# A change to a kernel

A Trainium2 kernel in Tile for eight cores. Each change is traced through the code before it is run; then its result is given, and at the end why.

## The reference

~~~python
import math
import jax, jax.numpy as jnp
from jax import lax
import numpy as np
D_MODEL = 1024
BATCH = 1
SEQ = 2048
DEPTH = 1
MIX_WIDTH = D_MODEL
GLA_WIDTH = MIX_WIDTH // 2
GLA_HEADS = 4
GLA_DV = GLA_WIDTH // GLA_HEADS
GLA_DK = GLA_DV // 2
GLA_KEY_WIDTH = GLA_HEADS * GLA_DK
GATE_RANK = 16
GATE_TAU = 16.0
CHUNK = 64
FNET_WIDTH = MIX_WIDTH - GLA_WIDTH
FNET_GROUPS = 4
FNET_GDIM = FNET_WIDTH // FNET_GROUPS
LN_EPS = 1e-5
RMS_EPS = 1e-6
DEEPNORM_ALPHA = (2.0 * DEPTH) ** 0.25
DEEPNORM_BETA = (8.0 * DEPTH) ** -0.25
_SPLITS = [GLA_KEY_WIDTH,
           GLA_KEY_WIDTH,
           GLA_WIDTH,
           GATE_RANK,
           GATE_RANK,
           GLA_WIDTH,
           FNET_WIDTH,
           FNET_WIDTH]
IN_WIDTH = sum(_SPLITS)
_OFFSETS = list(np.cumsum(_SPLITS)[:-1])
kernel_name = "hybrid_gla_fnet_deepnorm_encoder"
def _gla_chunked(q, k, v, log_a):
    B, S, H, DK = q.shape
    DV = v.shape[-1]
    n = S // CHUNK
    def to_chunks(t):
        return t.reshape(B, n, CHUNK, H, t.shape[-1]).transpose(1, 0, 3, 2, 4)
    qc, kc, vc, gc = (to_chunks(t) for t in (q, k, v, log_a))
    bc = jnp.cumsum(gc, axis=3)
    mask = jnp.tril(jnp.ones((CHUNK, CHUNK), dtype=bool))[:, :, None]
    def step(state, inp):
        qi, ki, vi, bi = inp
        b_last = bi[:, :, -1:, :]
        diff = bi[:, :, :, None, :] - bi[:, :, None, :, :]
        decay = jnp.exp(jnp.where(mask, diff, -jnp.inf))
        scores = jnp.einsum('bhid,bhjd,bhijd->bhij', qi, ki, decay)
        o = (jnp.einsum('bhij,bhjv->bhiv', scores, vi)
             + jnp.einsum('bhid,bhdv->bhiv', qi * jnp.exp(bi), state))
        k_dec = ki * jnp.exp(b_last - bi)
        state = (jnp.exp(b_last)[:, :, 0, :, None] * state
                 + jnp.einsum('bhjd,bhjv->bhdv', k_dec, vi))
        return state, o
    state0 = jnp.zeros((B, H, DK, DV), jnp.float32)
    _, o = lax.scan(step, state0, (qc, kc, vc, bc))
    return o.transpose(1, 0, 3, 2, 4).reshape(B, S, H, DV)
def _layernorm(x, g, b):
    xf = x.astype(jnp.float32)
    mu = jnp.mean(xf, axis=-1, keepdims=True)
    var = jnp.mean(jnp.square(xf - mu), axis=-1, keepdims=True)
    y = (xf - mu) * lax.rsqrt(var + LN_EPS) * g.astype(jnp.float32) + b.astype(jnp.float32)
    return y.astype(x.dtype)
def setup_float32(seed: int = 0) -> dict:
    key = jax.random.key(0)
    ks = jax.random.split(key, 12)
    x = jax.random.normal(ks[0], (BATCH, SEQ, D_MODEL), jnp.float32)
    w_in = jax.random.normal(ks[1], (DEPTH, D_MODEL, IN_WIDTH), jnp.float32) * D_MODEL ** -0.5
    v0, v1 = 2 * GLA_KEY_WIDTH, 2 * GLA_KEY_WIDTH + GLA_WIDTH
    w_in = w_in.at[:, :, v0:v1].multiply(DEEPNORM_BETA)
    w_gate_up_fwd = jax.random.normal(ks[2], (DEPTH, GATE_RANK, GLA_KEY_WIDTH), jnp.float32) * GATE_RANK ** -0.5
    b_gate_fwd = jax.random.normal(ks[3], (DEPTH, GLA_KEY_WIDTH), jnp.float32) * 0.1
    w_gate_up_bwd = jax.random.normal(ks[4], (DEPTH, GATE_RANK, GLA_KEY_WIDTH), jnp.float32) * GATE_RANK ** -0.5
    b_gate_bwd = jax.random.normal(ks[5], (DEPTH, GLA_KEY_WIDTH), jnp.float32) * 0.1
    gla_norm_g = 1.0 + 0.02 * jax.random.normal(ks[6], (DEPTH, GLA_WIDTH), jnp.float32)
    w_fnet = jax.random.normal(ks[7], (DEPTH, FNET_GROUPS, FNET_GDIM, FNET_GDIM), jnp.float32) * FNET_GDIM ** -0.5
    w_out = jax.random.normal(ks[8], (DEPTH, MIX_WIDTH, D_MODEL), jnp.float32) * (MIX_WIDTH ** -0.5 * DEEPNORM_BETA)
    ln_g = 1.0 + 0.02 * jax.random.normal(ks[9], (DEPTH, D_MODEL), jnp.float32)
    ln_b = 0.02 * jax.random.normal(ks[10], (DEPTH, D_MODEL), jnp.float32)
    return {"x": x, "w_in": w_in, "w_gate_up_fwd": w_gate_up_fwd, "b_gate_fwd": b_gate_fwd,
            "w_gate_up_bwd": w_gate_up_bwd, "b_gate_bwd": b_gate_bwd, "gla_norm_g": gla_norm_g,
            "w_fnet": w_fnet, "w_out": w_out, "ln_g": ln_g, "ln_b": ln_b}
def reference_float32(x, w_in, w_gate_up_fwd, b_gate_fwd, w_gate_up_bwd, b_gate_bwd, gla_norm_g,
              w_fnet, w_out, ln_g, ln_b):
    B, S, _ = x.shape
    f32 = jnp.float32
    for l in range(DEPTH):
        proj = jnp.einsum('bsd,de->bse', x, w_in[l])
        q, k, v, gf_lr, gb_lr, z_gla, u, z_fnet = jnp.split(proj, _OFFSETS, axis=-1)
        qh = (q.astype(f32) * (GLA_DK ** -0.5)).reshape(B, S, GLA_HEADS, GLA_DK)
        kh = k.astype(f32).reshape(B, S, GLA_HEADS, GLA_DK)
        vh = v.astype(f32).reshape(B, S, GLA_HEADS, GLA_DV)
        log_af = jax.nn.log_sigmoid(
            jnp.einsum('bsr,rk->bsk', gf_lr.astype(f32), w_gate_up_fwd[l].astype(f32))
            + b_gate_fwd[l].astype(f32)) / GATE_TAU
        log_ab = jax.nn.log_sigmoid(
            jnp.einsum('bsr,rk->bsk', gb_lr.astype(f32), w_gate_up_bwd[l].astype(f32))
            + b_gate_bwd[l].astype(f32)) / GATE_TAU
        log_af = log_af.reshape(B, S, GLA_HEADS, GLA_DK)
        log_ab = log_ab.reshape(B, S, GLA_HEADS, GLA_DK)
        o_fwd = _gla_chunked(qh, kh, vh, log_af)
        flip = lambda t: jnp.flip(t, axis=1)
        o_bwd = flip(_gla_chunked(flip(qh), flip(kh), flip(vh), flip(log_ab)))
        o = o_fwd + o_bwd
        o = o * lax.rsqrt(jnp.mean(jnp.square(o), axis=-1, keepdims=True) + RMS_EPS)
        o = o.reshape(B, S, GLA_WIDTH) * gla_norm_g[l].astype(f32)
        y_gla = o * jax.nn.silu(z_gla.astype(f32))
        ug = u.astype(f32).reshape(B, S, FNET_GROUPS, FNET_GDIM)
        uf = jnp.fft.fft2(ug, axes=(1, 3), norm='ortho').real.astype(f32)
        uf = jnp.einsum('bsgc,gcd->bsgd', uf, w_fnet[l].astype(f32)).reshape(B, S, FNET_WIDTH)
        y_fnet = uf * jax.nn.silu(z_fnet.astype(f32))
        mix = jnp.concatenate([y_gla, y_fnet], axis=-1).astype(x.dtype)
        y = jnp.einsum('bse,ed->bsd', mix, w_out[l])
        x = _layernorm(DEEPNORM_ALPHA * x + y, ln_g[l], ln_b[l])
    return x
_drawn_inputs = setup_float32
def setup_float32(seed=0):
    import zlib
    import numpy as np
    out = dict(_drawn_inputs(seed))
    spreads = {}
    factors = {'w_gate_up_fwd': 4.062,
     'b_gate_fwd': 8.0,
     'w_gate_up_bwd': 3.977,
     'b_gate_bwd': 8.0,
     'gla_norm_g': 8.0,
     'ln_g': 2.85,
     'ln_b': 2.921}
    for name, (base, spread) in spreads.items():
        noise = np.random.default_rng([zlib.crc32(name.encode()), seed]).standard_normal(out[name].shape)
        drawn = base * np.exp(spread * noise) if base else spread * noise
        out[name] = __import__('jax').numpy.asarray(drawn.astype(out[name].dtype))
    for name, factor in factors.items():
        out[name] = (out[name] * factor).astype(out[name].dtype)
    return out
def setup_inputs():
    return {k: jnp.asarray(v).astype(jnp.bfloat16) for k, v in setup_float32(0).items()}
def reference(**inputs):
    out = reference_float32(**{k: v.astype(jnp.float32) for k, v in inputs.items()})
    return jax.tree.map(lambda v: v.astype(jnp.bfloat16), out)
~~~

## The kernel

This version passes the check below.

~~~python
import numpy as np
import ml_dtypes
import concourse.bass as bass
from concourse import mybir
from concourse.replica_groups import get_cc_xor_peer_info
BF = mybir.dt.bfloat16
F32 = mybir.dt.float32
AF = mybir.ActivationFunctionType
ALU = mybir.AluOpType
NPBF = ml_dtypes.bfloat16
S, D = 2048, 1024
GROUPS = [list(range(8))]
ALPHA = 2.0 ** 0.25
KN = 129
def input_shard_spec():
    return {}
def _shared_consts():
    r = np.arange(128)
    i_ = np.eye(128)
    s, t = r[:, None], r[None, :]
    f = -1.0 / 16.0
    parts = {
        "I": i_,
        "ON": np.full((128, 1), f),
        "TF": np.concatenate([(s <= t) * 1.0 - (s <= 63), (s <= t) * 1.0, (s > t) * 1.0], 1) * f,
        "TB": np.concatenate([(s >= t) * 1.0 - (s >= 64), (s >= t) * 1.0, (s < t) * 1.0], 1) * f,
        "MF": (s < t) * 1.0 + 2.0 * (s == t),
        "MB": (s > t) * 1.0,
        "CC": np.cos(2 * np.pi * s * t / 128),
        "SC": np.sin(2 * np.pi * s * t / 128),
        "O1": np.full((128, 128), 1.0 / 128),
    }
    off, o = {}, 0
    for k, v in parts.items():
        off[k] = o
        o += v.shape[1]
    return np.concatenate(list(parts.values()), 1).astype(NPBF), off
def _core_tables():
    n = np.arange(1024) + 0.5
    tabs = []
    for c in range(8):
        k = np.arange(KN) + 128 * c
        th = 2 * np.pi * n[:, None] * k[None, :] / S
        cs = np.cos(th).reshape(8, 128, KN).transpose(1, 0, 2)
        sn = np.sin(th).reshape(8, 128, KN).transpose(1, 0, 2)
        ko = np.concatenate([k[0:128], k[128:0:-1]])
        al = np.cos(np.pi * ko / S)[None].repeat(128, 0) / ALPHA
        be = np.sin(np.pi * ko / S)[None].repeat(128, 0) / ALPHA
        tabs.append(np.concatenate([cs.reshape(128, -1), sn.reshape(128, -1), al, be], 1))
    return np.stack(tabs).astype(NPBF)
def kernel(tc, ins, outs):
    nc = tc.nc
    x, w_in, w_out = ins["x"], ins["w_in"], ins["w_out"]
    out = outs[0]
    cst_np, co = _shared_consts()
    ctab_np = _core_tables()
    cst_d = nc.inline_tensor(cst_np, name="cst_tab")
    ctab_d = nc.inline_tensor(ctab_np, name="core_tab")
    pid = nc.sync.partition_id()
    NCST = cst_np.shape[1]
    NTAB = ctab_np.shape[2]
    PE, ACT, DVE, POOL = (getattr(mybir.EngineType, n) for n in ("PE", "Activation", "DVE", "Pool"))
    with tc.sbuf_pool(name="sb", bufs=1) as sb, tc.psum_pool(name="pp", bufs=8) as pp, tc.manual_schedule(engines={PE, ACT, DVE}):
        def ps(shape, dtype=F32):
            return pp.tile(shape, dtype, tag="ps", name="ps")
        def T(shape, dtype=BF, name=None):
            return sb.tile(shape, dtype, name=name)
        ident = T([128, 128], name="ident")
        cst = T([128, NCST], name="cst")
        xab = T([128, 2, D], name="xab")
        wvg = T([128, 8, 544], name="wvg")
        wbig = T([128, 4, 8, 512], name="wbig")
        wqk, wu, wzg, wzf = (wbig[:, i] for i in range(4))
        wo = T([128, 8, D], name="wo")
        w2 = T([33, 512], name="w2")
        wf = T([128, 512], name="wf")
        tab = T([128, NTAB], name="tab")
        lng = T([128, D], name="lng")
        lnb = T([128, D], name="lnb")
        gg = T([128, 4], name="gg")
        def win(c0, c1, a0=0, a1=8):
            return w_in[0, a0 * 128:a1 * 128, c0:c1].rearrange("(a p) c -> p a c", p=128)
        warm = T([128, 512], name="warm")
        nc.vector.memset(warm[:], 0.0)
        nc.vector.memset(w2[:], 0.0)
        nc.scalar.dma_start(out=ident[:], in_=cst_d[:, 0:128])
        nc.scalar.dma_start(out=wvg[:, 0:2], in_=win(512, 1056, 0, 2))
        nc.scalar.dma_start(out=w2[0:16, 0:256], in_=ins["w_gate_up_fwd"][0, :, :])
        nc.scalar.dma_start(out=w2[16:32, 256:512], in_=ins["w_gate_up_bwd"][0, :, :])
        nc.scalar.dma_start(out=w2[32:33, 0:256], in_=ins["b_gate_fwd"][0:1, :])
        nc.scalar.dma_start(out=w2[32:33, 256:512], in_=ins["b_gate_bwd"][0:1, :])
        nc.sync.dma_start(out=xab[:, 0, :], in_=x[0, bass.ds(pid * 128, 128), :])
        nc.sync.dma_start(out=xab[:, 1, :], in_=x[0, bass.ds(pid * (-128) + 1920, 128), :])
        nc.sync.dma_start(out=wvg[:, 2:5], in_=win(512, 1056, 2, 5))
        nc.sync.dma_start(out=wvg[:, 5:8], in_=win(512, 1056, 5, 8))
        nc.sync.dma_start(out=wqk[:, :, 256:512], in_=win(256, 512))
        nc.sync.dma_start(out=cst[:], in_=cst_d[:, :])
        nc.sync.dma_start(out=wu, in_=win(1568, 2080))
        nc.sync.dma_start(out=wqk[:, :, 0:256], in_=win(0, 256))
        nc.sync.dma_start(out=wzg, in_=win(1056, 1568))
        nc.sync.dma_start(out=wzf, in_=win(2080, 2592))
        def load_after(prod, dst, src):
            ld = nc.sync.dma_start(out=dst, in_=src)
            tc.add_manual_dep(ld.ins, prod.ins.name, mybir.DependencyInfo(mybir.DependencyClass.Sync, mybir.DependencyReason.DATA), reason="load")
        def C(name, lo=0, n=128):
            return cst[:, co[name] + lo: co[name] + lo + n]
        eps_r = T([128, 1], F32, name="eps_r")
        eps_l = T([128, 1], F32, name="eps_l")
        nc.vector.memset(eps_r[:], 1e-6)
        nc.vector.memset(eps_l[:], 1e-5 / ALPHA ** 2)
        gT = T([33, 256], name="gT")
        nc.vector.memset(gT[32:33, :], 1.0)
        nc.scalar.preload_act_table_set("natural_log_exp_and_others")
        mm = nc.tensor.matmul
        pw = ps([128, 512])
        def keep_warm(k, n=512):
            for _ in range(k):
                mm(pw[:, 0:n], lhsT=warm[:, 0:128], rhs=warm[:, 0:n], start=True, stop=True)
        keep_warm(10)
        xT = T([128, 8, 256], name="xT")
        for t in range(2):
            p = ps([128, 8, 128], BF)
            for d in range(8):
                nc.tensor.transpose(p[:, d, :], xab[:, t, d * 128:(d + 1) * 128], ident[:])
            if t == 0:
                nc.vector.tensor_copy(xT[:, :, 0:128], p[:])
            else:
                nc.scalar.copy(xT[:, :, 128:256], p[:])
        xTr = T([128, 8, 128], name="xTr")
        nc.gpsimd.tensor_copy(xTr[:], xT[:, :, 255:127:-1])
        keep_warm(4)
        pg = ps([32, 256])
        pv = [ps([128, 512]) for _ in range(2)]
        L, v = [None, None], [None, None]
        def decay():
            p, y = [], []
            for t in range(2):
                p.append(ps([128, 512]))
                mm(p[t][:], lhsT=gT[:, t * 128:(t + 1) * 128], rhs=w2[:], start=True, stop=True)
            for t in range(2):
                y.append(sb.tile([128, 512], F32, name="gy", tag="f512", bufs=2))
                nc.vector.tensor_scalar(y[t][:], p[t][:], -40.0, None, op0=ALU.max)
                nc.scalar.activation(y[t][:], y[t][:], AF.Exp, scale=-1.0)
                nc.scalar.activation(y[t][:], y[t][:], AF.Ln, bias=1.0)
            for t in range(2):
                L[t] = T([128, 512], name=f"L{t}")
                nc.vector.scalar_tensor_tensor(L[t][:], p[t][:], -1.0, y[t][:], op0=ALU.mult, op1=ALU.max)
        def vpart(t, d0, d1):
            for d in range(d0, d1):
                mm(pv[t][:], lhsT=xT[:, d, t * 128:(t + 1) * 128], rhs=wvg[:, d, 0:512], start=d == 0, stop=d == 7)
        for d0, d1 in ((0, 2), (2, 5), (5, 8)):
            for d in range(d0, d1):
                mm(pg[:], lhsT=wvg[:, d, 512:544], rhs=xT[:, d, :], start=d == 0, stop=d == 7)
            if d1 == 8:
                nc.vector.tensor_copy(gT[0:32, :], pg[:])
            vpart(0, d0, d1)
            if d1 < 8:
                vpart(1, d0, d1)
        decay()
        vpart(1, 5, 8)
        for t in range(2):
            v[t] = T([128, 512], name=f"v{t}")
            nc.scalar.copy(v[t][:], pv[t][:])
        def projT(w, c0):
            p = ps([128, 2, 256])
            for j in range(2):
                for d in range(8):
                    mm(p[:, j, :], lhsT=w[:, d, c0 + j * 128:c0 + (j + 1) * 128], rhs=xT[:, d, :], start=d == 0, stop=d == 7)
            return p
        qT = T([128, 2, 2, 128], name="qT")
        kT = T([128, 2, 2, 128], name="kT")
        p = projT(wqk, 256)
        nc.vector.tensor_copy(kT[:].rearrange("p a t i -> p a (t i)"), p[:])
        send = T([128, 8, 2, 66], name="send")
        s5 = send[:].rearrange("p (e h) s f -> p e h s f", h=2)
        ens, kds = [], []
        for t in range(2):
            p = ps([128, 512])
            mm(p[:, 0:256], lhsT=C("TF", 256), rhs=L[t][:, 0:256], start=True, stop=True)
            mm(p[:, 256:512], lhsT=C("TB", 256), rhs=L[t][:, 256:512], start=True, stop=True)
            en = sb.tile([128, 2, 256], BF, name="en", tag="en", bufs=2)
            nc.scalar.activation(en[:].rearrange("p a b -> p (a b)"), p[:], AF.Exp)
            ens.append(en)
        pt = ps([128, 4, 2])
        for dr in range(2):
            for a in range(2):
                for t in range(2):
                    s = t if dr == 0 else 1 - t
                    mm(pt[:, dr * 2 + a, s:s + 1], lhsT=L[t][:, dr * 256 + a * 128:dr * 256 + (a + 1) * 128],
                       rhs=C("ON", 0, 1), start=True, stop=True)
        dec = T([128, 4, 2], F32, name="dec")
        nc.scalar.activation(dec[:], pt[:], AF.Exp)
        for vh in range(2):
            nc.vector.tensor_copy(s5[:, :, vh, :, 64], dec[:])
            nc.vector.tensor_tensor(s5[:, :, vh, :, 65], dec[:], s5[:, :, vh, :, 64], op=ALU.subtract)
        pk = ps([128, 2, 2, 128], BF)
        for t in range(2):
            for a in range(2):
                nc.tensor.transpose(pk[:, t, a, :], kT[:, a, t, :], ident[:])
        for t in range(2):
            kd = sb.tile([128, 2, 256], BF, name="kd", tag="kd", bufs=2)
            nc.vector.tensor_tensor(kd[:], pk[:, t].rearrange("p a i -> p (a i)").unsqueeze(1).broadcast_to([128, 2, 256]), ens[t][:], op=ALU.mult)
            kds.append(kd)
        pA = ps([128, 512])
        for d in range(6):
            mm(pA[:], lhsT=xT[:, d, 0:128], rhs=wu[:, d, :], start=d == 0, stop=False)
        for t in range(2):
            p = ps([128, 2, 4, 64])
            for dr in range(2):
                for h in range(4):
                    r0 = 64 * (h % 2)
                    mm(p[r0:r0 + 64, dr, 2 * (h // 2):2 * (h // 2) + 2, :].rearrange("p a f -> p (a f)"), lhsT=kds[t][:, dr, h * 64:(h + 1) * 64],
                       rhs=v[t][:, h * 128:(h + 1) * 128], start=True, stop=True)
            nc.vector.tensor_copy(send[:, 0:4, t, 0:64], p[:, 0])
            last = nc.scalar.copy(send[:, 4:8, 1 - t, 0:64], p[:, 1])
        recv = T([128, 8, 2, 66], name="recv")
        with tc.collective(replica_groups=GROUPS, shared_outs=[recv[:]], sems=1) as cc:
            inc = cc.remote_dma_broadcast_einops(recv[:].rearrange("p r s f -> p r (s f)"), send[:].rearrange("p r s f -> p r (s f)"),
                                                 remote_sem=cc.sems[0], rearrange="R P S F -> S P R F")
            cc.wait_inc(cc.sems[0], inc, acquire=[recv[:]])
        load_after(last, wf[:].rearrange("p (g d) -> p g d", g=4), ins["w_fnet"][0].rearrange("g c d -> c g d"))
        load_after(last, gg[:], ins["gla_norm_g"][0, :].rearrange("(h p) -> p h", p=128))
        load_after(last, tab[:], ctab_d[bass.ds(pid, 1), :, :].rearrange("o p f -> p (o f)"))
        for d in range(6, 8):
            mm(pA[:], lhsT=xT[:, d, 0:128], rhs=wu[:, d, :], start=False, stop=d == 7)
        ua = T([128, 512], F32, name="ua")
        nc.scalar.copy(ua[:], pA[:])
        pB = ps([128, 512])
        for d in range(8):
            mm(pB[:], lhsT=xTr[:, d, :], rhs=wu[:, d, :], start=d == 0, stop=d == 7)
        umine = T([128, 1024], name="umine")
        nc.vector.tensor_tensor(umine[:, 0:512], ua[:], pB[:], op=ALU.add)
        nc.vector.tensor_tensor(umine[:, 512:1024], ua[:], pB[:], op=ALU.subtract)
        uall = T([128, 8, 1024], name="uall")
        with tc.collective(replica_groups=GROUPS, shared_outs=[uall[:]], sems=1) as cc:
            inc = cc.remote_dma_broadcast_einops(uall[:], umine[:], remote_sem=cc.sems[0], repeat="R p f -> S p R f")
            cc.wait_inc(cc.sems[0], inc, acquire=[uall[:]])
        ggb = T([128, 4, 128], name="ggb")
        nc.vector.tensor_scalar(ggb[:], gg[:].unsqueeze(2).broadcast_to([128, 4, 128]), 1.0 / ALPHA, None, op0=ALU.mult)
        ab = tab[:, 16 * KN:16 * KN + 512].rearrange("p (a k) -> p a k", a=2)
        def silu(w, t):
            ts = slice(t * 128, (t + 1) * 128)
            p = ps([128, 4, 128])
            for j in range(4):
                for d in range(8):
                    mm(p[:, j, :], lhsT=w[:, d, j * 128:(j + 1) * 128], rhs=xT[:, d, ts], start=d == 0, stop=d == 7)
            s = sb.tile([128, 4, 128], BF, name="sz", tag="sz", bufs=4)
            nc.scalar.activation(s[:], p[:], AF.Silu)
            return s
        def gate_g(t):
            s = silu(wzg, t)
            szg = T([128, 4, 128], name=f"szg{t}")
            nc.vector.tensor_tensor(szg[:], s[:], ggb[:], op=ALU.mult)
            return szg
        def gate_f(t):
            s = silu(wzf, t)
            szf = T([128, 4, 2, 128], name=f"szf{t}")
            for q in range(2):
                nc.vector.tensor_tensor(szf[:, :, q, :], s[:], ab[:, q, t * 128:(t + 1) * 128].unsqueeze(1).broadcast_to([128, 4, 128]), op=ALU.mult)
            return szf
        dsum = T([128, 8, 2], F32, name="dsum")
        st = T([128, 16, 64], F32, name="st")
        back = T([128, 8, 2, 64], name="back")
        nc.vector.memset(st[:, 0, :], 0.0)
        nc.vector.tensor_tensor(dsum[:], recv[:, :, :, 64], recv[:, :, :, 65], op=ALU.add)
        order = [(r, 0) for r in range(8)] + [(r, 1) for r in range(7, -1, -1)]
        def step(i):
            r, s = order[i]
            nc.vector.scalar_tensor_tensor(st[:, i + 1, :], st[:, i, :], dsum[:, r, s:s + 1], recv[:, r, s, 0:64], op0=ALU.mult, op1=ALU.add)
            if i == 6:
                nc.gpsimd.tensor_copy(back[:, :, 0, :], st[:, 0:8, :])
        for i in range(3):
            step(i)
        p = projT(wqk, 0)
        nc.vector.tensor_scalar(qT[:].rearrange("p a t i -> p a (t i)"), p[:], 0.125, None, op0=ALU.mult)
        Adiag, qS, qms, kms, factors = [[None, None], [None, None]], [], [], [], []
        for dr in range(2):
            ex = T([128, 2, 2, 2, 128], name=f"ex{dr}")
            nx = T([128, 2, 2, 128], name=f"nx{dr}")
            for t in range(2):
                p = ps([128, 2, 256])
                for a in range(2):
                    mm(p[:, a, :], lhsT=L[t][:, dr * 256 + a * 128:dr * 256 + (a + 1) * 128],
                       rhs=C("TB" if dr else "TF", 0, 256), start=True, stop=True)
                nc.scalar.activation(ex[:, t].rearrange("p a k i -> p a (k i)"), p[:], AF.Exp)
                nc.scalar.activation(nx[:, t], p[:, :, 0:128], AF.Exp, scale=-1.0)
            qm = T([128, 2, 2, 128], name=f"qm{dr}")
            km = T([128, 2, 2, 128], name=f"km{dr}")
            qs = T([128, 2, 2, 128], name=f"qs{dr}")
            for t in range(2):
                factors.append((qm[:, t], qT[:, :, t, :], ex[:, t, :, 0, :]))
                factors.append((km[:, t], kT[:, :, t, :], nx[:, t]))
            for t in range(2):
                factors.append((qs[:, t], qT[:, :, t, :], ex[:, t, :, 1, :]))
            qS.append(qs)
            qms.append(qm)
            kms.append(km)
        for i, (o, f0, f1) in enumerate(factors):
            nc.vector.tensor_tensor(o, f0, f1, op=ALU.mult)
            step(i + 3)
        last = nc.vector.tensor_copy(back[:, :, 1, :], st[:, 15:7:-1, :])
        Sin = T([128, 2, 8, 64], name="Sin")
        with tc.collective(replica_groups=GROUPS, shared_outs=[Sin[:]], sems=1) as cc:
            inc = cc.remote_dma_broadcast_einops(Sin[:], back[:], remote_sem=cc.sems[0], rearrange="R P S s F -> S P s R F")
            cc.wait_inc(cc.sems[0], inc, acquire=[Sin[:]])
        wov = w_out[0].rearrange("(a p) d -> p a d", p=128)
        load_after(last, wo[:, 0:4], wov[:, 0:4])
        load_after(last, wo[:, 4:8], wov[:, 4:8])
        load_after(last, lng[:], ins["ln_g"][0, :].partition_broadcast(128))
        load_after(last, lnb[:], ins["ln_b"][0, :].partition_broadcast(128))
        nc.scalar.preload_act_table_set("silu_and_others")
        szgA = gate_g(0)
        for dr in range(2):
            m = C("MB" if dr else "MF").unsqueeze(1).broadcast_to([128, 4, 128])
            for j in range(2):
                r = slice(64 * j, 64 * j + 64)
                p = ps([128, 2, 2, 128])
                for t in range(2):
                    for a in range(2):
                        mm(p[:, t, a, :], lhsT=kms[dr][r, t, a, :], rhs=qms[dr][r, t, a, :], start=True, stop=True)
                A = T([128, 2, 2, 128], name=f"A{dr}{j}")
                nc.vector.tensor_tensor(A[:].rearrange("p t a i -> p (t a) i"), p[:].rearrange("p t a i -> p (t a) i"), m, op=ALU.mult)
                Adiag[dr][j] = A
        szgB = gate_g(1)
        szfA = gate_f(0)
        szfB = gate_f(1)
        m1 = T([128, 512], name="m1")
        m2 = T([128, 512], name="m2")
        nm2 = T([128, 512], name="nm2")
        p = ps([128, 512])
        mm(p[:], lhsT=C("CC"), rhs=wf[:], start=True, stop=True)
        nc.scalar.activation(m1[:], p[:], AF.Copy, scale=1.0 / 512)
        p = ps([128, 512])
        mm(p[:], lhsT=C("SC"), rhs=wf[:], start=True, stop=True)
        nc.scalar.activation(m2[:], p[:], AF.Copy, scale=1.0 / 512)
        nc.scalar.activation(nm2[:], p[:], AF.Copy, scale=-1.0 / 512)
        nc.scalar.preload_act_table_set("natural_log_exp_and_others")
        mix = T([128, 8, 256], name="mix")
        dv = tab[:, 0:16 * KN].rearrange("p (e a k) -> p e a k", e=2, a=8)
        rt = T([128, 4, 2, KN], name="rt")
        o2s, poss = [], []
        def attend(t):
            o2 = sb.tile([128, 2, 256], BF, name="o2", tag="o2", bufs=2)
            pos = []
            for j in range(2):
                po = ps([128, 2, 128])
                r = slice(64 * j, 64 * j + 64)
                first = True
                for a in range(2):
                    h = 2 * a + j
                    for dr in range(2):
                        mm(po[:, a, :], lhsT=v[t][:, h * 128:(h + 1) * 128], rhs=Adiag[dr][j][:, t, a, :], start=first, stop=False)
                        first = False
                for a in range(2):
                    for dr in range(2):
                        s = t if dr == 0 else 1 - t
                        mm(po[:, a, :], lhsT=Sin[r, s, dr * 4 + a * 2:dr * 4 + a * 2 + 2, :].rearrange("p h f -> p (h f)"),
                           rhs=qS[dr][r, t, a, :], start=False, stop=a == 1 and dr == 1)
                nc.scalar.activation(o2[:, j], po[:].rearrange("p a i -> p (a i)"), AF.Square)
                pos.append(po)
            o2s.append(o2)
            poss.append(pos)
        def rms(t, szg):
            pm = ps([128, 2, 2, 128])
            mm(pm[:].rearrange("p j a i -> p (j a i)"), lhsT=C("O1"), rhs=o2s[t][:].rearrange("p j f -> p (j f)"), start=True, stop=True)
            rr = sb.tile([128, 2, 2, 128], F32, name="rr", tag="f512", bufs=2)
            nc.scalar.activation(rr[:], pm[:], AF.Ln, bias=eps_r[:])
            nc.scalar.activation(rr[:], rr[:], AF.Exp, scale=-0.5)
            o = T([128, 4, 128], name=f"on{t}")
            for j in range(2):
                nc.vector.tensor_tensor(o[:, j:4:2, :], poss[t][j][:], rr[:, j], op=ALU.mult)
            nc.vector.tensor_tensor(mix[:, 0:4, t * 128:(t + 1) * 128], o[:], szg[:], op=ALU.mult)
        def dft(g):
            p = ps([128, 2, KN])
            for e in range(2):
                for a in range(8):
                    mm(p[:, e, :], lhsT=uall[:, a, e * 512 + g * 128:e * 512 + (g + 1) * 128], rhs=dv[:, e, a, :], start=a == 0, stop=a == 7)
            nc.vector.tensor_copy(rt[:, g], p[:])
        def fnet(t, gs):
            p2 = ps([128, 2, 2, 128])
            sl = slice(0, 128) if t == 0 else slice(128, 0, -1)
            for gi, g in enumerate(gs):
                c = slice(g * 128, (g + 1) * 128)
                for q, mo in ((0, nm2 if t == 0 else m2), (1, m2 if t == 0 else nm2)):
                    mm(p2[:, gi, q, :], lhsT=m1[:, c], rhs=rt[:, g, q, sl], start=True, stop=False)
                    mm(p2[:, gi, q, :], lhsT=mo[:, c], rhs=rt[:, g, 1 - q, sl], start=False, stop=True)
            return p2
        def fnet_mix(t, gs, p2, szf):
            yt = sb.tile([128, 2, 2, 128], BF, name="yt", tag="yt", bufs=2)
            nc.vector.tensor_tensor(yt[:], p2[:], szf[:, gs[0]:gs[0] + 2], op=ALU.mult)
            nc.vector.tensor_tensor(mix[:, 4 + gs[0]:6 + gs[0], t * 128:(t + 1) * 128], yt[:, :, 0, :], yt[:, :, 1, :], op=ALU.add)
        dft(0)
        attend(0)
        dft(1)
        rms(0, szgA)
        attend(1)
        dft(2)
        rms(1, szgB)
        p01 = fnet(0, (0, 1))
        fnet_mix(0, (0, 1), p01, szfA)
        dft(3)
        res = T([128, 2, D], name="res")
        rall = [wbig[:, 0:2].rearrange("p w a c -> p (w a c)").rearrange("p (r d) -> p r d", r=8), uall[:]]
        masks = [get_cc_xor_peer_info(r, r).peer_dma_mask for r in range(8)]
        total = sum(bin(m).count("1") for m in masks)
        def out_gla(t):
            ph = []
            for n in range(2):
                p = ps([128, 512])
                hs = slice(n * 512, (n + 1) * 512)
                mm(p[:], lhsT=ident[:], rhs=xab[:, t, hs], start=True, stop=False)
                for e in range(4):
                    mm(p[:], lhsT=mix[:, e, t * 128:(t + 1) * 128], rhs=wo[:, e, hs], start=False, stop=False)
                ph.append(p)
            return ph
        def finish_tile(cc, t, ph):
            stt = sb.tile([128, 2, 6], F32, name="stt", tag="stt", bufs=2)
            for n in range(2):
                hs = slice(n * 512, (n + 1) * 512)
                for e in (4, 5, 6, 7):
                    mm(ph[n][:], lhsT=mix[:, e, t * 128:(t + 1) * 128], rhs=wo[:, e, hs], start=False, stop=e == 7)
                nc.vector.bn_stats(stt[:, n, :], ph[n][:])
            mv = sb.tile([128, 2], F32, name="mv", tag="mv", bufs=2)
            nc.vector.bn_aggr(mv[:], stt[:].rearrange("p a b -> p (a b)"))
            rs = sb.tile([128, 1], F32, name="rs", tag="rs", bufs=2)
            nc.scalar.activation(rs[:], mv[:, 1:2], AF.Ln, bias=eps_l[:])
            nc.scalar.activation(rs[:], rs[:], AF.Exp, scale=-0.5)
            hn = sb.tile([128, D], F32, name="hn", tag="hn", bufs=1)
            cuts = (0, 256, D)
            for n in range(2):
                bs = slice(n * 512, (n + 1) * 512)
                nc.vector.scalar_tensor_tensor(hn[:, bs], ph[n][:], mv[:, 0:1], lng[:, bs], op0=ALU.subtract, op1=ALU.mult)
                hs = slice(cuts[n], cuts[n + 1])
                if n == 1:
                    nc.vector.scalar_tensor_tensor(res[:, t, 256:512], hn[:, 256:512], rs[:], lnb[:, 256:512], op0=ALU.mult, op1=ALU.add)
                    nc.vector.scalar_tensor_tensor(res[:, t, bs], hn[:, bs], rs[:], lnb[:, bs], op0=ALU.mult, op1=ALU.add)
                else:
                    nc.vector.scalar_tensor_tensor(res[:, t, hs], hn[:, hs], rs[:], lnb[:, hs], op0=ALU.mult, op1=ALU.add)
                sem = cc.sems[2 * t + n]
                for arm in tc.SwitchCoreId([POOL], n=128):
                    r = arm.logical % 8
                    peer = get_cc_xor_peer_info(arm.logical, r)
                    slot = r if t == 0 else 7 - r
                    cc.remote_dma(rall[t][:, slot, hs], res[:, t, hs], remote_sem=sem, pid=peer.peer_pid,
                                  routing_id=peer.peer_routing_id, dma_engine_mask=peer.peer_dma_mask)
                    if r == 0:
                        cc.wait_inc(sem, total, acquire=[rall[t][:, :, hs]])
                with tc.If(pid == 0):
                    nc.sync.dma_start(out=out[0, t * 1024:(t + 1) * 1024, hs].rearrange("(r p) d -> p r d", p=128), in_=rall[t][:, :, hs])
        with tc.collective(replica_groups=GROUPS, shared_outs=rall, sems=4) as cc:
            ph = out_gla(0)
            p23 = fnet(0, (2, 3))
            fnet_mix(0, (2, 3), p23, szfA)
            finish_tile(cc, 0, ph)
            p01 = fnet(1, (0, 1))
            p23 = fnet(1, (2, 3))
            fnet_mix(1, (0, 1), p01, szfB)
            fnet_mix(1, (2, 3), p23, szfB)
            finish_tile(cc, 1, out_gla(1))
~~~

## The check

Each version is built for the chip and then run in the instruction-level simulator with its race detector on. The run must end, and the outputs must be finite and agree with the reference within bounds. A version can fail by a data race, a semaphore race, a deadlock, NaN or inf, wrong values, a read of memory that it has not written, or a refusal by the build. The simulator fills memory that was never written with NaN and refuses most reads of bytes that still belong to an earlier tile. Tile gives a tile its slot at its first write; tiles of one tag take their slots in the order in which the code first writes them, while other ready work may be reordered; a deadlock over slots is found when the kernel is built.

## Change 1, to the kernel above

~~~diff
--- before.py
+++ after.py
@@ -43,10 +43,9 @@
         th = 2 * np.pi * n[:, None] * k[None, :] / S
         cs = np.cos(th).reshape(8, 128, KN).transpose(1, 0, 2)
         sn = np.sin(th).reshape(8, 128, KN).transpose(1, 0, 2)
-        ko = np.concatenate([k[0:128], k[128:0:-1]])
-        al = np.cos(np.pi * ko / S)[None].repeat(128, 0) / ALPHA
-        be = np.sin(np.pi * ko / S)[None].repeat(128, 0) / ALPHA
-        tabs.append(np.concatenate([cs.reshape(128, -1), sn.reshape(128, -1), al, be], 1))
+        al = np.cos(np.pi * k / S)[None].repeat(128, 0)
+        be = np.sin(np.pi * k / S)[None].repeat(128, 0)
+        tabs.append(np.concatenate([cs.reshape(128, -1), sn.reshape(128, -1), al, be, be, -al], 1))
     return np.stack(tabs).astype(NPBF)
 def kernel(tc, ins, outs):
     nc = tc.nc
@@ -237,7 +236,7 @@
             cc.wait_inc(cc.sems[0], inc, acquire=[uall[:]])
         ggb = T([128, 4, 128], name="ggb")
         nc.vector.tensor_scalar(ggb[:], gg[:].unsqueeze(2).broadcast_to([128, 4, 128]), 1.0 / ALPHA, None, op0=ALU.mult)
-        ab = tab[:, 16 * KN:16 * KN + 512].rearrange("p (a k) -> p a k", a=2)
+        ab = tab[:, 16 * KN:20 * KN].rearrange("p (w a k) -> p w a k", w=2, a=2)
         def silu(w, t):
             ts = slice(t * 128, (t + 1) * 128)
             p = ps([128, 4, 128])
@@ -253,11 +252,7 @@
             nc.vector.tensor_tensor(szg[:], s[:], ggb[:], op=ALU.mult)
             return szg
         def gate_f(t):
-            s = silu(wzf, t)
-            szf = T([128, 4, 2, 128], name=f"szf{t}")
-            for q in range(2):
-                nc.vector.tensor_tensor(szf[:, :, q, :], s[:], ab[:, q, t * 128:(t + 1) * 128].unsqueeze(1).broadcast_to([128, 4, 128]), op=ALU.mult)
-            return szf
+            return silu(wzf, t)
         dsum = T([128, 8, 2], F32, name="dsum")
         st = T([128, 16, 64], F32, name="st")
         back = T([128, 8, 2, 64], name="back")
@@ -327,13 +322,14 @@
         m1 = T([128, 512], name="m1")
         m2 = T([128, 512], name="m2")
         nm2 = T([128, 512], name="nm2")
+        mscale = 1.0 / (512 * ALPHA)
         p = ps([128, 512])
         mm(p[:], lhsT=C("CC"), rhs=wf[:], start=True, stop=True)
-        nc.scalar.activation(m1[:], p[:], AF.Copy, scale=1.0 / 512)
+        nc.scalar.activation(m1[:], p[:], AF.Copy, scale=mscale)
         p = ps([128, 512])
         mm(p[:], lhsT=C("SC"), rhs=wf[:], start=True, stop=True)
-        nc.scalar.activation(m2[:], p[:], AF.Copy, scale=1.0 / 512)
-        nc.scalar.activation(nm2[:], p[:], AF.Copy, scale=-1.0 / 512)
+        nc.scalar.activation(m2[:], p[:], AF.Copy, scale=mscale)
+        nc.scalar.activation(nm2[:], p[:], AF.Copy, scale=-mscale)
         nc.scalar.preload_act_table_set("natural_log_exp_and_others")
         mix = T([128, 8, 256], name="mix")
         dv = tab[:, 0:16 * KN].rearrange("p (e a k) -> p e a k", e=2, a=8)
@@ -375,20 +371,20 @@
             for e in range(2):
                 for a in range(8):
                     mm(p[:, e, :], lhsT=uall[:, a, e * 512 + g * 128:e * 512 + (g + 1) * 128], rhs=dv[:, e, a, :], start=a == 0, stop=a == 7)
-            nc.vector.tensor_copy(rt[:, g], p[:])
-        def fnet(t, gs):
-            p2 = ps([128, 2, 2, 128])
+            for w in range(2):
+                tt = sb.tile([128, 2, KN], F32, name="tt", tag="tt", bufs=2)
+                nc.vector.tensor_tensor(tt[:], p[:], ab[:, w], op=ALU.mult)
+                nc.vector.tensor_tensor(rt[:, g, w], tt[:, 0], tt[:, 1], op=ALU.add)
+        def fnet(t):
+            p2 = ps([128, 4, 128])
             sl = slice(0, 128) if t == 0 else slice(128, 0, -1)
-            for gi, g in enumerate(gs):
+            for g in range(4):
                 c = slice(g * 128, (g + 1) * 128)
-                for q, mo in ((0, nm2 if t == 0 else m2), (1, m2 if t == 0 else nm2)):
-                    mm(p2[:, gi, q, :], lhsT=m1[:, c], rhs=rt[:, g, q, sl], start=True, stop=False)
-                    mm(p2[:, gi, q, :], lhsT=mo[:, c], rhs=rt[:, g, 1 - q, sl], start=False, stop=True)
+                mm(p2[:, g, :], lhsT=m1[:, c], rhs=rt[:, g, 0, sl], start=True, stop=False)
+                mm(p2[:, g, :], lhsT=(m2 if t == 0 else nm2)[:, c], rhs=rt[:, g, 1, sl], start=False, stop=True)
             return p2
-        def fnet_mix(t, gs, p2, szf):
-            yt = sb.tile([128, 2, 2, 128], BF, name="yt", tag="yt", bufs=2)
-            nc.vector.tensor_tensor(yt[:], p2[:], szf[:, gs[0]:gs[0] + 2], op=ALU.mult)
-            nc.vector.tensor_tensor(mix[:, 4 + gs[0]:6 + gs[0], t * 128:(t + 1) * 128], yt[:, :, 0, :], yt[:, :, 1, :], op=ALU.add)
+        def fnet_mix(t, p2, szf):
+            nc.vector.tensor_tensor(mix[:, 4:8, t * 128:(t + 1) * 128], p2[:], szf[:], op=ALU.mult)
         dft(0)
         attend(0)
         dft(1)
@@ -396,13 +392,11 @@
         attend(1)
         dft(2)
         rms(1, szgB)
-        p01 = fnet(0, (0, 1))
-        fnet_mix(0, (0, 1), p01, szfA)
         dft(3)
         res = T([128, 2, D], name="res")
         rall = [wbig[:, 0:2].rearrange("p w a c -> p (w a c)").rearrange("p (r d) -> p r d", r=8), uall[:]]
         masks = [get_cc_xor_peer_info(r, r).peer_dma_mask for r in range(8)]
-        total = sum(bin(m).count("1") for m in masks)
+        total = sum(bin(m).count("1") for m in masks[1:])
         def out_gla(t):
             ph = []
             for n in range(2):
@@ -425,35 +419,39 @@
             rs = sb.tile([128, 1], F32, name="rs", tag="rs", bufs=2)
             nc.scalar.activation(rs[:], mv[:, 1:2], AF.Ln, bias=eps_l[:])
             nc.scalar.activation(rs[:], rs[:], AF.Exp, scale=-0.5)
-            hn = sb.tile([128, D], F32, name="hn", tag="hn", bufs=1)
-            cuts = (0, 256, D)
-            for n in range(2):
-                bs = slice(n * 512, (n + 1) * 512)
-                nc.vector.scalar_tensor_tensor(hn[:, bs], ph[n][:], mv[:, 0:1], lng[:, bs], op0=ALU.subtract, op1=ALU.mult)
-                hs = slice(cuts[n], cuts[n + 1])
+            nb = sb.tile([128, 1], F32, name="nb", tag="nb", bufs=2)
+            hn = sb.tile([128, 512], F32, name="hn", tag="hn", bufs=2)
+            hb = sb.tile([128, 512], BF, name="hb", tag="hb", bufs=2)
+            nc.vector.scalar_tensor_tensor(hn[:], ph[0][:], mv[:, 0:1], lng[:, 0:512], op0=ALU.subtract, op1=ALU.mult)
+            nc.vector.tensor_scalar(nb[:], mv[:, 0:1], rs[:], -1.0, op0=ALU.mult, op1=ALU.mult)
+            nc.scalar.activation(hb[:], ph[1][:], AF.Identity, scale=rs[:], bias=nb[:])
+            nc.vector.scalar_tensor_tensor(res[:, t, 0:256], hn[:, 0:256], rs[:], lnb[:, 0:256], op0=ALU.mult, op1=ALU.add)
+            for n, hs in enumerate((slice(0, 256), slice(256, D))):
                 if n == 1:
                     nc.vector.scalar_tensor_tensor(res[:, t, 256:512], hn[:, 256:512], rs[:], lnb[:, 256:512], op0=ALU.mult, op1=ALU.add)
-                    nc.vector.scalar_tensor_tensor(res[:, t, bs], hn[:, bs], rs[:], lnb[:, bs], op0=ALU.mult, op1=ALU.add)
-                else:
-                    nc.vector.scalar_tensor_tensor(res[:, t, hs], hn[:, hs], rs[:], lnb[:, hs], op0=ALU.mult, op1=ALU.add)
+                    nc.vector.tensor_tensor(hb[:], hb[:], lng[:, 512:1024], op=ALU.mult)
+                    nc.vector.tensor_tensor(res[:, t, 512:1024], hb[:], lnb[:, 512:1024], op=ALU.add)
                 sem = cc.sems[2 * t + n]
+                rest = slice(1, 8) if t == 0 else slice(0, 7)
+                own = 0 if t == 0 else 7
                 for arm in tc.SwitchCoreId([POOL], n=128):
                     r = arm.logical % 8
-                    peer = get_cc_xor_peer_info(arm.logical, r)
-                    slot = r if t == 0 else 7 - r
-                    cc.remote_dma(rall[t][:, slot, hs], res[:, t, hs], remote_sem=sem, pid=peer.peer_pid,
-                                  routing_id=peer.peer_routing_id, dma_engine_mask=peer.peer_dma_mask)
                     if r == 0:
-                        cc.wait_inc(sem, total, acquire=[rall[t][:, :, hs]])
+                        cc.wait_entry_barrier(synchronizes=[rall[t][:, :, hs]])
+                        cc.wait_inc(sem, total, acquire=[rall[t][:, rest, hs]])
+                    else:
+                        peer = get_cc_xor_peer_info(arm.logical, r)
+                        cc.remote_dma(rall[t][:, r if t == 0 else 7 - r, hs], res[:, t, hs], remote_sem=sem, pid=peer.peer_pid,
+                                      routing_id=peer.peer_routing_id, dma_engine_mask=peer.peer_dma_mask)
                 with tc.If(pid == 0):
-                    nc.sync.dma_start(out=out[0, t * 1024:(t + 1) * 1024, hs].rearrange("(r p) d -> p r d", p=128), in_=rall[t][:, :, hs])
+                    ov = out[0, t * 1024:(t + 1) * 1024, hs].rearrange("(r p) d -> p r d", p=128)
+                    nc.sync.dma_start(out=ov[:, own], in_=res[:, t, hs])
+                    nc.sync.dma_start(out=ov[:, rest], in_=rall[t][:, rest, hs])
         with tc.collective(replica_groups=GROUPS, shared_outs=rall, sems=4) as cc:
             ph = out_gla(0)
-            p23 = fnet(0, (2, 3))
-            fnet_mix(0, (2, 3), p23, szfA)
+            pA = fnet(0)
+            pB = fnet(1)
+            fnet_mix(0, pA, szfA)
+            fnet_mix(1, pB, szfB)
             finish_tile(cc, 0, ph)
-            p01 = fnet(1, (0, 1))
-            p23 = fnet(1, (2, 3))
-            fnet_mix(1, (0, 1), p01, szfB)
-            fnet_mix(1, (2, 3), p23, szfB)
             finish_tile(cc, 1, out_gla(1))
~~~

### Trace

1. The hunks in order.
 - `_core_tables`: the trailing columns become `al, be, be, -al`, each KN=129 wide and without the 1/ALPHA factor.
 - `ab` becomes a view (w, a, k) of `tab`.
 - `gate_f` returns the `sz` tile; the `szf` tiles go.
 - `mscale` now carries 1/ALPHA into `m1`, `m2`, `nm2`.
 - `dft` replaces its copy by two products and adds through the new tag `tt`.
 - `fnet` fills one tile `[128, 4, 128]`; `fnet_mix` is one multiply; tag `yt` goes.
 - `total` drops `masks[0]`.
 - `finish_tile`: `hn` is halved with two bufs, tags `nb` and `hb` are new, and the second half goes through ACT.
 - Core 0 no longer sends to itself; it calls `wait_entry_barrier`, and its own rows leave from `res`.
 - The tail calls `fnet(0)` and `fnet(1)` before `finish_tile(0)`.

2. Table shape. Cosine and sine take 2·8·129 = 2064 columns, and four blocks of 129 end at 2580. `NTAB = ctab_np.shape[2]` follows, and `tab[:, 16 * KN:20 * KN]` is 2064 to 2580, inside the tile. `ab[:, 0]` is (al, be) and `ab[:, 1]` is (be, -al), each [128, 2, 129]. The load into `tab` covers the whole row, so every new column is written.

3. Does the algebra still hold? For t=0 the old code gave al(m1·r0 − m2·r1) + be(m1·r1 + m2·r0). Regrouped, that is m1(al·r0 + be·r1) + m2(be·r0 − al·r1). The new `rt[:, g, 0]` is al·p0 + be·p1, and `rt[:, g, 1]` is be·p0 − al·p1, with `m2` applied. They agree. For t=1 the old sign pair was m2, nm2: m1(al·r0 + be·r1) − m2(be·r0 − al·r1); the new code takes `nm2`. The old gate used `k[128:0:-1]` for t=1. The new weighting precedes `slice(128, 0, -1)`, so column 0 uses index 128 for both data and weight, and column 127 uses index 1. The 1/ALPHA appears once, in `mscale`. Values agree.

4. `dft` operands. `p` is [128, 2, 129] fp32, 1032 bytes, one bank. `tensor_tensor(tt[:], p[:], ab[:, w])` has one PSUM input and one SBUF input; the Trainium skill's PSUM page forbids only a second PSUM input. The add reads two SBUF halves of `tt`, both starting at partition 0. Eight `tt` tiles pass through two slots, each released by the add right behind it on DVE. Closed.

5. Accumulation in `fnet`. Four groups of 128 fp32 columns fill exactly 2 KiB. For g=0 the pair runs start=True then stop=True; g=1 starts only after that, and likewise g=2 and g=3. The Trainium skill's PSUM page says a start clears bits over the bank, not data, so finished groups keep their sums. No group is open when another starts.

6. Can the `sz` tag run out, now that `szfA` and `szfB` stay alive until `fnet_mix`? The tag has `bufs=4`; writers in order are `gate_g(0)`, `gate_g(1)`, `gate_f(0)`, `gate_f(1)`. Four tiles, four slots, no fifth request.

7. PSUM slots at the tail. The `po` tiles end at `rms(1)`, and `dft(3)` frees its tile on DVE. Then `ph` takes 2, `pA` and `pB` take 2: four live, and `out_gla(1)` adds two after `finish_tile(0)` has been written. Eight slots exist, and each release hangs on work earlier in program order. The reused names `pA` and `pB` have no later old reader. `mix[:, 4:8]` for t=0 is written before the `finish_tile(0)` matmuls, and for t=1 before `finish_tile(1)`.

8. `finish_tile` values. `nb` = mean·rs·(−1) is written after `rs`. ACT forms hb = ph1·rs − mean·rs, then DVE multiplies by `lng[:, 512:1024]` and adds `lnb`: the same normalised result with additional bf16 roundings of about 0.4 percent. The first half still takes `hn` then `rs`. For n=0, `hs` is 0:256 and is written before the send; for n=1, 256:1024 is covered by the 256:512 and 512:1024 writes ahead of the send. Identity is filler in every activation set by the Trainium skill's ScalarE page, so the Ln/Exp set serves. `ph[1]` on ACT and `ph[0]` on DVE are different banks.

9. Semaphore count. Arms r=1..7 each send one DMA to core 0, adding popcount(masks[r]); r=0 sends none. `masks[1:]` sums exactly those seven. Four pairs (t, n) use `cc.sems[0..3]`, one each, so increments of one pair cannot meet another's wait.

10. Rows read at core 0. For t=0 peers fill slots 1..7, `rest` is 1:8 and own is 0, rows 0–127. For t=1 slots are 7−r = 6..0, `rest` is 0:7 and own is 7, rows 1920–2047, which is where pid 0 loads `xab[:, 1]`. Acquire and read name the same slots; the never-filled slot is not read. `ov[:, own]` and `res[:, t, hs]` are both [128, width], disjoint from the other DMA's destination.

11. With the self-send gone, does anything hold peers back from `wbig[:, 0:2]` and `uall`? The collective still has `shared_outs=rall`. Core 0 now calls `wait_entry_barrier(synchronizes=[rall[t][:, :, hs]])` in the place where its send stood, before `wait_inc`; the other arms still enter through `remote_dma`. Earlier readers of `wu`, `wqk` and `uall` stand before the collective in the code. The builder's handling of four such calls is not printed; no conflict follows from the printed lines.

12. Space: `szf` frees 4096 bytes and `yt` 2048; `tt` takes 2064, `hb` 2048, `hn` is level. The total shrinks.

13. Weighing up: arithmetic, slots, counts and rows close. The riskiest access is the peers' write into core 0's `rall`, held back by `shared_outs=rall` and the other arms' entry through `remote_dma`, with the seven-sender `total` for its arrival; the new call beside it is core 0's `cc.wait_entry_barrier(synchronizes=[rall[t][:, :, hs]])`. The forecast is a pass, with the leftover doubt in that barrier call.

Verdict before the run: it passes the check (chance of passing: 82 in 100).

### Result

The version passed the check.

## Why change 1 passed

A near version gave wrong values:

~~~text
AssertionError: relative error 1.065978e-01 > 2e-2
assert 0.10659781762753655 < 0.02
~~~

From that version to this one:

~~~diff
--- before.py
+++ after.py
@@ -329,6 +329,6 @@
         p = ps([128, 512])
         mm(p[:], lhsT=C("SC"), rhs=wf[:], start=True, stop=True)
-        nc.scalar.activation(m2[:], p[:], AF.Copy, scale=-mscale)
-        nc.scalar.activation(nm2[:], p[:], AF.Copy, scale=mscale)
+        nc.scalar.activation(m2[:], p[:], AF.Copy, scale=mscale)
+        nc.scalar.activation(nm2[:], p[:], AF.Copy, scale=-mscale)
         nc.scalar.preload_act_table_set("natural_log_exp_and_others")
         mix = T([128, 8, 256], name="mix")
~~~

The easiest place to break was a sign in the reworked Fourier path. With `m1`, `m2` for the cosine and sine matrices, the old code at t=0 gave al(m1·r0 − m2·r1) + be(m1·r1 + m2·r0). Regrouped, that is m1(al·r0 + be·r1) + m2(be·r0 − al·r1).

The table order `al, be, be, -al` makes `dft` form exactly those two brackets in `rt[:, g, 0]` and `rt[:, g, 1]`. At t=1 the old signs of the sine terms flip, so the second bracket needs −m2. The line `lhsT=(m2 if t == 0 else nm2)[:, c]` supplies it, provided that `m2` is written with `scale=mscale` and `nm2` with `scale=-mscale`.

The near version exchanged those two scales. Every sine term changed sign for both row halves, while shapes, order and semaphores stayed the same. The values were finite but wrong, which fits `relative error 1.065978e-01 > 2e-2`. The message is only the final comparison; the tie to the two scales comes from their being the only lines that differ. The deciding rule is algebra in the code.

The factor 1/ALPHA left the table and entered `mscale` once. With core 0's self-send gone, `masks[1:]` counts exactly the seven remaining senders. No run on a chip is shown.

The trace in hindsight. The forecast was right. Step 3 decided it: its regrouping holds for both halves, and it fixes the sign that the near version got wrong. Step 9 recounts too: seven sending arms match `masks[1:]`. Step 11 left open how the builder handles four `wait_entry_barrier` calls, which is not printed; the pass settles that the checker accepts them and reports no race, and nothing about a chip.

To carry over. When a per-column weighting is moved ahead of a matmul, as here, expand both versions term by term for each row half, and check the sign of each scaled matrix and that each scale factor enters once.
